# A change to a kernel

A Trainium2 kernel in raw Bass. Each change is traced through the code before it is run; then its result is given, and at the end why.

## The inputs

From the reference program:

~~~python
D_MODEL = 1024
BATCH = 1
SEQ = 2048
DEPTH = 1
D_G = D_MODEL // 4
N_GROUPS = 5
D_MIX = N_GROUPS * D_G
N_SUB = 4
HEAD_DIM = D_G // N_SUB
CONV_A = 3
CONV_D = 31
CHUNK = 128
POOL_WINDOWS = (2, 4, 8, 16)
MEM_LEN = 256
LN_EPS = 1e-5
DEEPNORM_ALPHA = (2.0 * DEPTH) ** 0.25
DEEPNORM_BETA = (8.0 * DEPTH) ** -0.25
SPLIT_SIZES = (D_G, D_G, D_G, D_G, D_G, D_G, D_G, D_G, D_G, D_MIX)
D_IN = sum(SPLIT_SIZES)
SPLIT_OFFSETS = tuple(int(o) for o in np.cumsum(SPLIT_SIZES)[:-1])
N_META = 16
GRID_W = 64
Q_BLOCK = 128
ROPE_THETA = 10000.0
MLA_HEADS = 4
Q_LORA = 256
KV_LORA = 128
NOPE_DIM = 128
ROPE_DIM = 64
V_DIM = 128
QK_DIM = NOPE_DIM + ROPE_DIM
GQA_HEADS = 4
GQA_KV_HEADS = 2
GQA_DIM = 128
AXIAL_HALF = GQA_DIM // 2
MLA_WIDTH = MLA_HEADS * V_DIM
GQA_WIDTH = GQA_HEADS * GQA_DIM
MIX_WIDTH = MLA_WIDTH + GQA_WIDTH
IN_SPLITS = (Q_LORA, KV_LORA, ROPE_DIM, GQA_HEADS * GQA_DIM, GQA_KV_HEADS * GQA_DIM, GQA_KV_HEADS * GQA_DIM)
IN_COLS = sum(IN_SPLITS)
def setup_inputs(seed=0):
    out = dict(first_inputs(seed))
    for name, value in second_inputs(seed + 1).items():
        if name != "x":
            out[name + "_2"] = value
    return out
def setup_inputs(seed=0):
    import zlib
    import numpy as np
    out = dict(_drawn_inputs(seed))
    spreads = {}
    factors = {'sg_ln_g': 5.808,
     'sg_ln_b': 6.113,
     'sg_b': 3.312,
     'pool_scale': 2.736,
     'cc_dw_b': 3.941,
     'cc_ln_g': 3.944,
     'cc_ln_b': 3.445,
     'g_q_gqa_2': 3.469,
     'g_k_gqa_2': 3.15,
     'b_router_2': 3.089,
     'b_gate_up_2': 8.0,
     'b_down_2': 6.446,
     'ln2_b_2': 2.85}
    for name, (base, spread) in spreads.items():
        noise = np.random.default_rng([zlib.crc32(name.encode()), seed]).standard_normal(out[name].shape)
        drawn = base * np.exp(spread * noise) if base else spread * noise
        out[name] = __import__('jax').numpy.asarray(drawn.astype(out[name].dtype))
    for name, factor in factors.items():
        out[name] = (out[name] * factor).astype(out[name].dtype)
    return out
~~~

## The kernel

This version passes the check below. Parts that the changes do not touch are left out, as marked.

~~~python
import itertools
from contextlib import ExitStack, nullcontext
import numpy as np
import concourse.bass as bass
from concourse import mybir
ALU = mybir.AluOpType
ACT = mybir.ActivationFunctionType
AX = mybir.AxisListType.X
F32 = mybir.dt.float32
F32R = mybir.dt.float32r
I32 = mybir.dt.int32
U32 = mybir.dt.uint32
S = 2048
D = 1024
# ... lines 15 to 25 left out
SQK_M = 192 ** -0.5
SQK_G = 128 ** -0.5
PC_CONVA, PC_DW, PC_DWB, PC_CLG, PC_CLB, PC_PS, PC_GQA, PC_GKV = 0, 6, 68, 70, 72, 74, 76, 78
# ... lines 29 to 46 left out
        self.sem = since.sem if since else nc.alloc_semaphore(name)
# ... lines 48 to 59 left out
        self.sem = since.sem if since else nc.alloc_semaphore(name)
# ... lines 61 to 66 left out
class Gate:
    def __init__(self, nc):
        self.over = {e: nc.alloc_semaphore(f"over_{e}") for e in ("pe", "dve", "act", "pool", "sp")}
# ... lines 70 to 79 left out
    nc.sync.sem_inc(G.over["sp"], 1)
    for eng in (nc.tensor, nc.vector, nc.scalar, nc.gpsimd, nc.sync):
# ... lines 82 to 88 left out
def mixer_stage(nc, A, banks, yTd, ident, eps_ln, ctx):
    M = Stage()
    M.A, M.yTd, M.ident, M.eps = A, yTd, ident, eps_ln
    def sb(name, shape, dt=F32):
        return ctx.enter_context(nc.sbuf_tensor("m_" + name, shape, dt))
    M.raw = sb("raw", [128, 3, 2048])
    M.xh = sb("xh", [128, 2, 8, CH], F32R)
    M.xl = sb("xl", [128, 2, 8, CH], F32R)
    M.wh = sb("wh", [128, 2, 8, 256], F32R)
    M.wl = sb("wl", [128, 2, 8, 256], F32R)
# ... lines 99 to 138 left out
    def pair(*k):
        return [k + (0,), k + (1,)]
# ... lines 141 to 143 left out
    for c in range(4):
# ... lines 145 to 156 left out
        def lows(k):
            return [("lo",) + u + (i,) for u in units_behind(M, c, k) for i in range(2)]
# ... lines 159 to 204 left out
    sp, A = nc.sync, M.A
# ... lines 206 to 240 left out
        b, _, before = bank[key]
# ... lines 242 to 288 left out
    def project(c, k, between=None):
# ... lines 290 to 368 left out
def mixer_act(nc, M):
    act, ps, v, a, A = nc.scalar, M.ps, M.v, M.a, M.A
# ... lines 371 to 380 left out
    def product(*key):
        act.wait_ge(*filled(M, key))
        return ps[M.bank[key][0]]
    def high(u):
        kind, c, k = u
        n = M.place[u]
        act.wait_ge(M.rawld[n % 3].sem, 16 * (n // 3 + 1))
        if kind == "x" and c >= 2:
            act.wait_ge(*filled(M, ("p", c - 2, 13, 1)))
        if kind == "w" and M.turn_of[u] >= 2:
            act.wait_ge(*filled(M, ("p",) + M.groups[M.turn_of[u] - 2][1:] + (1,)))
        for i, (r, hi, lo) in enumerate(split_halves(M, u)):
            act.copy(hi, r).then_inc(*a.step("hi", *u, i))
# ... lines 394 to 401 left out
    def weigh(c, m):
# ... lines 403 to 405 left out
        for h in range(4):
            p = ps[M.bank[("s", c, m, h % 2)][0]]
            t = act.activation(M.pe_[:, h, :], p[:, (h // 2) * 256:(h // 2 + 1) * 256], ACT.Exp,
                               bias=nb[:, h:h + 1], scale=0.125, accum_out=sm[:, h:h + 1])
# ... lines 410 to 422 left out
    def gate(c, k, behind):
# ... lines 424 to 434 left out
    for c in range(4):
# ... lines 436 to 496 left out
        for j in range(2):
            act.activation(M.acc[:, j, :], M.acc[:, j, :], ACT.Silu, bias=M.pc[:, PC_CLB + j:PC_CLB + j + 1],
                           scale=M.pc[:, PC_CLG + j:PC_CLG + j + 1]).then_inc(*a.step("silu", c, j))
# ... lines 500 to 520 left out
def mixer_dve(nc, M):
    dve, ps, v, a, g = nc.vector, M.ps, M.v, M.a, M.g
    st, pc = M.st, M.pc
    def product(*key):
        dve.wait_ge(*filled(M, key))
        return ps[M.bank[key][0]]
# ... lines 527 to 538 left out
    def window(c, j):
# ... lines 540 to 543 left out
        for i in range(2):
            lo = 64 * i
            src = (M.tmp2, M.tmp3)[j][:, i, :]
# ... lines 547 to 556 left out
    def low(u):
        for i, (r, hi, lo) in enumerate(split_halves(M, u)):
            dve.wait_ge(*a.at("hi", *u, i))
            dve.tensor_tensor(lo, r, hi.bitcast(F32), ALU.subtract).then_inc(*v.step("lo", *u, i))
    def lows(c, k):
        for u in units_behind(M, c, k):
            low(u)
# ... lines 564 to 666 left out
            dve.tensor_tensor(M.yT[:, 2 + j, :], M.yT[:, 2 + j, :], M.tmp[:, j, :], ALU.mult).then_inc(*v.step("gu", c, j))
# ... lines 668 to 674 left out
def mixer_pool(nc, M):
# ... lines 676 to 680 left out
    def sums(c, j):
# ... lines 682 to 684 left out
        src, w = M.Ct[:, j, :], 1
        for i in range(2 if j == 0 else 4):
# ... lines 687 to 690 left out
            src = out
# ... lines 692 to 706 left out
def join_stage(nc, A, banks, yTd, h0d, w2r, eps_ln, since, ctx):
    J = Stage()
    J.A, J.yTd, J.h0d, J.w2r, J.eps = A, yTd, h0d, w2r, eps_ln
    def sb(name, shape, dt=F32):
        return ctx.enter_context(nc.sbuf_tensor("j_" + name, shape, dt))
# ... lines 712 to 722 left out
    first = [("y", i, q) for i in range(2) for q in range(2)] + [("wo", k) for k in range(10)]
# ... lines 724 to 726 left out
    for i in range(17):
        now, back = i < 16, i >= 1
# ... lines 729 to 748 left out
def join_sync(nc, J):
    sp, A = nc.sync, J.A
    def rows(i):
        if i >= 2:
            sp.wait_ge(*J.v.at("y", i - 2, 1))
        lo = i % 2 * 128
        sp.dma_start(J.yr[:, i % 2], J.yTd[i // 2, :, :, lo:lo + 128]).then_inc(*J.yld[i % 2].more())
# ... lines 756 to 786 left out
        b, _, before = J.bank[("out", i, n)]
# ... lines 788 to 814 left out
def join_act(nc, J):
# ... lines 816 to 819 left out
    def high(i):
        act.wait_ge(J.yld[i % 2].sem, 16 * (i // 2 + 1))
        if i >= 2:
            act.wait_ge(*filled(J, ("out", i - 2, 1)))
        for q in range(2):
            act.copy(J.yh[:, i % 2, 5 * q:5 * q + 5].rearrange("p a b -> p (a b)"),
                     J.yr[:, i % 2, 5 * q:5 * q + 5].rearrange("p a b -> p (a b)")).then_inc(*a.step("y", i, q))
# ... lines 827 to 843 left out
def join_dve(nc, J):
    dve, v, a, g = nc.vector, J.v, J.a, J.g
    def low(i):
        for q in range(2):
            dve.wait_ge(*a.at("y", i, q))
            dve.tensor_tensor(J.yl[:, i % 2, 5 * q:5 * q + 5].rearrange("p a b -> p (a b)"),
                              J.yr[:, i % 2, 5 * q:5 * q + 5].rearrange("p a b -> p (a b)"),
                              J.yh[:, i % 2, 5 * q:5 * q + 5].rearrange("p a b -> p (a b)").bitcast(F32), ALU.subtract).then_inc(*v.step("y", i, q))
# ... lines 852 to 887 left out
            dve.tensor_tensor(y, y, J.LN[:, 1, :], ALU.add).then_inc(*v.step("first", i - 1, 1))
# ... lines 889 to 896 left out
def join_pool(nc, J):
    pool, g, v = nc.gpsimd, J.g, J.v
    pool.wait_ge(J.lnld.sem, J.lnld.n)
    def scale(i, q, x):
        n = NM if i < 0 else 128
        pool.wait_ge(*v.at("ts", i, q))
        pool.tensor_tensor(x, x, J.LN[0:n, 2 * q, :], ALU.mult).then_inc(*g.step("mul", i, q))
        if q:
            pool.wait_ge(*g.at("mul", i, q))
            pool.tensor_tensor(x, x, J.LN[0:n, 3, :], ALU.add).then_inc(*g.step("add", i, q))
# ... lines 907 to 916 left out
def project_stage(nc, A, banks, h0d, qTd, kTd, vd, w2r, early, ident, eps_rms, since, ctx):
    P = Stage()
    P.A, P.h0d, P.qTd, P.kTd, P.vd, P.ident, P.eps = A, h0d, qTd, kTd, vd, ident, eps_rms
    def sb(name, shape, dt=F32):
        return ctx.enter_context(nc.sbuf_tensor("p_" + name, shape, dt))
# ... lines 922 to 970 left out
    sp, A = nc.sync, P.A
# ... lines 972 to 1008 left out
def project_pe(nc, P):
    pe, ps, v, a, g, ident = nc.tensor, P.ps, P.v, P.a, P.g, P.ident
    def opened(*key):
        b, _, before = P.bank[key]
# ... lines 1013 to 1020 left out
        for hf in range(2):
# ... lines 1022 to 1106 left out
    def product(*key):
        act.wait_ge(*filled(P, key))
        return ps[P.bank[key][0]]
# ... lines 1110 to 1113 left out
        for hf in range(2):
# ... lines 1115 to 1124 left out
        before = None
# ... lines 1126 to 1178 left out
def project_dve(nc, P):
# ... lines 1180 to 1182 left out
    def low(lo, src, hi):
        return dve.tensor_tensor(lo, src, hi.bitcast(F32), ALU.subtract)
    def turn(n):
# ... lines 1186 to 1188 left out
        for hf in range(2):
            ks = slice(4 * hf, 4 * hf + 4)
# ... lines 1191 to 1254 left out
    pool, g, v, A = nc.gpsimd, P.g, P.v, P.A
# ... lines 1256 to 1292 left out
            def sb(name, shape, dt=F32):
                return life.enter_context(nc.sbuf_tensor("a_" + name, shape, dt))
# ... lines 1295 to 1309 left out
        for to, h in ((self.K0, 0), (self.KR, 4)):
            sp.dma_start(to[:, :, 15 * 128:S].bitcast(F32), kTd[:, h, :, 15 * 128:S].rearrange("z p n -> p z n")).then_inc(*on.more())
def attend_stage(nc, A, banks, qTd, kTd, vd, od, ident, early, ctx):
    P = Stage()
    P.early = early
    P.qTd, P.kTd, P.vd, P.od, P.ident = qTd, kTd, vd, od, ident
    def sb(name, shape, dt=F32):
        return ctx.enter_context(nc.sbuf_tensor("a_" + name, shape, dt))
# ... lines 1318 to 1355 left out
    P.first = Loads(nc, "a_first")
# ... lines 1357 to 1362 left out
    G, z = (m - 5) // 4, (m - 5) % 4
    return G, list(range(4 * z, 4 * z + 4)) + ([16] if z == 3 else [])
def attend_sync(nc, P):
    sp, qTd, kTd, vd = nc.sync, P.qTd, P.kTd, P.vd
# ... lines 1367 to 1401 left out
    for G in range(P.N // 4):
# ... lines 1403 to 1412 left out
def attend_pe(nc, P):
    pe, ps, v, a, ident = nc.tensor, P.ps, P.v, P.a, P.ident
    def opened(*key):
        b, _, before = P.bank[key]
# ... lines 1417 to 1419 left out
    def scores(m, c):
        h, i = P.steps[m]
        lo, w = SCW[c]
        qs = slice(i * 128, (i + 1) * 128)
# ... lines 1424 to 1469 left out
        G, tiles = value_tiles(m)
# ... lines 1471 to 1481 left out
def attend_act(nc, P):
    act, ps, v, a = nc.scalar, P.ps, P.v, P.a
    for m in range(P.N + 6):
# ... lines 1485 to 1492 left out
        if m < P.N:
            scale = SQK_M if P.steps[m][0] < 4 else SQK_G
# ... lines 1495 to 1553 left out
class Route:
    def __init__(self, nc):
        self.raw = nc.alloc_sbuf_tensor("r_raw", [128, 2, 8, 512], F32)
        self.raw_full = [nc.alloc_semaphore(f"r_raw_full{i}") for i in range(2)]
        self.tab = nc.alloc_sbuf_tensor("r_tab", [5, GT + 1], I32)
        self.ngr = self.tab[0:1, GT:GT + 1]
def route_stage(nc, A, banks, h0d, od, h1d, sumd, tabd, R, ident, eps_ln, eps_rms, since, ctx):
    P = Stage()
    P.A, P.h0d, P.od, P.h1d, P.sumd, P.tabd, P.R, P.ident, P.eps_ln, P.eps_rms = A, h0d, od, h1d, sumd, tabd, R, ident, eps_ln, eps_rms
    def sb(name, shape, dt=F32):
        return ctx.enter_context(nc.sbuf_tensor("o_" + name, shape, dt))
# ... lines 1565 to 1572 left out
    P.before = sb("before", [128, 128])
# ... lines 1574 to 1578 left out
    P.pair = sb("pair", [128, 16, 4, 2], I32)
    P.slot = sb("slot", [128, 16, 4], U32)
# ... lines 1581 to 1587 left out
    P.hT = sb("hT", [128, 2, 8, 128])
# ... lines 1589 to 1616 left out
    for i in range(18):
        now, nxt, back, far = i < 16, i + 1 < 16, 1 <= i < 17, i >= 2
# ... lines 1619 to 1644 left out
    sp, A, v = nc.sync, P.A, P.v
# ... lines 1646 to 1673 left out
def route_pe(nc, P):
    pe, ps, v, a, g, ident = nc.tensor, P.ps, P.v, P.a, P.g, P.ident
    pe.wait_ge(P.const.sem, P.const.n)
    def opened(*key):
        b, _, before = P.bank[key]
# ... lines 1679 to 1683 left out
        for hf in range(2):
# ... lines 1685 to 1688 left out
    def project(i, n):
        p, f = opened("pj", i, n)
        if n == 0:
            pe.wait_ge(*v.at("to", i, 1))
# ... lines 1693 to 1701 left out
        for hf in range(2):
# ... lines 1703 to 1734 left out
    pe.transpose(p[0:5, 0:128], P.gt[:, 8:13], ident[:]).then_inc(f, 1)
def route_act(nc, P):
    act, ps, v, a = nc.scalar, P.ps, P.v, P.a
    def product(*key):
        act.wait_ge(*filled(P, key))
        return ps[P.bank[key][0]]
    def norms(i):
# ... lines 1742 to 1745 left out
        for hf in range(2):
# ... lines 1747 to 1750 left out
        act.activation(z[:, 2:4], z[:, 0:2], ACT.Sqrt, bias=P.eps_rms[:], scale=1.0 / 512).then_inc(*a.step("sd", i))
    def turn_o(i):
        for hf in range(2):
# ... lines 1754 to 1756 left out
            act.copy(P.oTh[:, i % 2, 4 * hf:4 * hf + 4, :].rearrange("p a b -> p (a b)"), p[:, :]).then_inc(*a.step("toh", i, hf))
    for k in range(8):
        act.wait_ge(P.wold[k % 5].sem, 16 * (k // 5 + 1))
        act.copy(P.woh[:, k, :], P.stage[k % 5]).then_inc(*a.step("wo", k))
# ... lines 1761 to 1763 left out
    for i in range(18):
        if i + 1 < 16:
            turn_o(i + 1)
        if 1 <= i < 17:
            for hf in range(2):
# ... lines 1769 to 1771 left out
                act.copy(P.hT[:, (i - 1) % 2, 4 * hf:4 * hf + 4, :].rearrange("p a b -> p (a b)"), p[:, :]).then_inc(*a.step("th", i - 1, hf))
        if i < 16:
            act.wait_ge(*v.at("ag", i))
            act.activation(P.sl_[:, 14:15], P.sl_[:, 13:14], ACT.Sqrt, bias=P.eps_ln[:], scale=1.0).then_inc(*a.step("lsd", i))
        if i + 2 < 16:
            norms(i + 2)
        if 1 <= i < 17:
            ex = P.ex[:, (i - 1) % 2]
            act.wait_ge(*v.at("neg", i - 1))
            act.activation(ex[:, 0:4], ex[:, 0:4], ACT.Exp, bias=ex[:, 4:5], scale=1.0, accum_out=ex[:, 5:6]).then_inc(*a.step("exp", i - 1))
def route_dve(nc, P):
    dve, ps, v, a, g, R = nc.vector, P.ps, P.v, P.a, P.g, P.R
    def product(*key):
        dve.wait_ge(*filled(P, key))
        return ps[P.bank[key][0]]
    def link(ins, *name):
        ins.then_inc(*v.step(*name))
        dve.wait_ge(*v.at(*name))
# ... lines 1790 to 1798 left out
    dve.tensor_copy(P.pair[:, :, :, 0], P.tokid[:].unsqueeze(2).to_broadcast([128, 16, 4])).then_inc(*v.step("ids"))
# ... lines 1800 to 1806 left out
        for hf in range(2):
# ... lines 1808 to 1810 left out
    def turn_o(i):
        for hf in range(2):
            ks = slice(4 * hf, 4 * hf + 4)
            dve.wait_ge(*a.at("toh", i, hf))
            dve.tensor_tensor(P.oTl[:, i % 2, ks, :].rearrange("p a b -> p (a b)"), ps[P.bank[("to", i, hf)][0]][:, :],
                              P.oTh[:, i % 2, ks, :].rearrange("p a b -> p (a b)").bitcast(F32), ALU.subtract).then_inc(*v.step("to", i, hf))
# ... lines 1817 to 1840 left out
        link(dve.scalar_tensor_tensor(out=P.sf[:], in0=P.idf[:, i, :], scalar=float(CAP), in1=P.pos[:, i, :],
                                      op0=ALU.mult, op1=ALU.add), "sf", i)
        link(dve.tensor_copy(P.slot[:, i, :], P.sf[:]), "slot", i)
# ... lines 1844 to 1859 left out
        link(dve.tensor_scalar(P.pair[:, i, :, 1].bitcast(F32), ex[:, 0:4], ex[:, 6:7], 1.0 / ALPHA, ALU.mult, ALU.mult), "gate", i)
# ... lines 1861 to 1899 left out
    for j, src in enumerate((P.erow[:], nb, gexc, exc, cnt[:, 0, :])):
# ... lines 1901 to 1915 left out
def route_pool(nc, P):
    pool, A, v, g, R = nc.gpsimd, P.A, P.v, P.g, P.R
# ... lines 1918 to 1928 left out
    for i in range(18):
# ... lines 1930 to 1934 left out
            pool.tensor_tensor(x, x, P.LN[:, 1, :], ALU.add).then_inc(*g.step("add", i))
        if i >= 2:
            pool.wait_ge(*v.at("slot", i - 2))
            if i == 2:
                pool.wait_ge(P.tab0.sem, P.tab0.n)
            for k in range(4):
                pool.indirect_dma_start(out=P.tabd, out_offset=bass.IndirectOffsetOnAxis(ap=P.slot[:, i - 2, k:k + 1], axis=0),
                                        in_=P.pair[:, i - 2, k, :], in_offset=None).then_inc(*P.scat.more())
    pool.wait_ge(P.scat.sem, P.scat.n)
def experts_stage(nc, A, banks, h1d, sumd, tabd, R, ident, ctx):
    E = Stage()
    E.A, E.h1d, E.sumd, E.tabd, E.R, E.ident = A, h1d, sumd, tabd, R, ident
    def sb(name, shape, dt=F32):
        return ctx.enter_context(nc.sbuf_tensor("e_" + name, shape, dt))
    def sem(name):
        return nc.alloc_semaphore("e_" + name)
# ... lines 1951 to 1966 stand in the diff
    E.gate = sb("gate", [128, 512])
# ... lines 1968 to 1981 stand in the diff
    E.g_full, E.g_free = sems("g_full", 5), sems("g_free", 5)
    E.bias_in, E.l_in = sem("bias_in"), sem("l_in")
    E.glu, E.sig, E.a_full, E.a_hi = sem("glu"), sem("sig"), sem("a_full"), sem("a_hi")
    E.out_full, E.y_full, E.out_free = sems("out_full", 4), sems("y_full", 4), sems("out_free", 4)
    E.own_in, E.own_full, E.summed = sem("own_in"), sem("own_full"), sem("summed")
    E.dv, E.warmed = sem("dv"), sem("warmed")
    return E
def take(eng, s, n=1):
    eng.wait_ge(s, n)
    eng.sem_inc(s, -n)
def product_bank(c, b):
# ... lines 1993 to 2001 stand in the diff
    n = len(widths) // 2
    with eng.If(m <= widths[n - 1]):
        by_width(eng, m, program, widths[:n])
    with eng.If(m > widths[n - 1]):
        by_width(eng, m, program, widths[n:])
def present(eng, r, b):
    return eng.If(r > b) if b else nullcontext()
SWIGLU_ALPHA = 1.702
def groups(E, eng):
# ... lines 2011 to 2036 stand in the diff
        for c in range(6):
            if c == 0:
                take(sp, E.bg_free)
                bias(en)
            if c == 2:
                take(sp, E.bd_free)
                sp.dma_start(E.bd[:], A["bdn"][bass.ds(e, 1), :].broadcast_to([128, 1024])).then_inc(E.bd_full, 16)
# ... lines 2044 to 2064 stand in the diff
            pool.indirect_dma_start(out=E.sumd, out_offset=bass.IndirectOffsetOnAxis(ap=E.own[:, b, 0:1], axis=0),
                                    in_=E.Y[:, b, :], in_offset=None, compute_op=ALU.add).then_inc(E.summed, 16)
            pool.wait_ge(E.summed, blk * 16 + (16 * b + 16))
            pool.sem_inc(E.out_free[b], 1)
    names = ("r1", "row1", "blk1", "r2", "blk2")
    kept = {n: pool.alloc_register("e_" + n) for n in names}
    fetched = [pool.alloc_register(f"e_fetched{b}") for b in range(4)]
    for x in list(kept.values()) + fetched:
        pool.reg_mov(x, 0)
    with pool.Fori(0, pool.value_load(E.R.ngr, min_val=1, max_val=GT - 4) + 2) as q:
        r = entry(E, pool, 1, q, 0, 4)
        row = entry(E, pool, 2, q, 0, NE * CAP - 512)
        r1, row1, blk1, r2, blk2 = (pool.snap(kept[n], min_val=0, max_val=m)
                                    for n, m in zip(names, (4, NE * CAP - 512, 4 * GT, 4, 4 * GT)))
# ... lines 2079 to 2087 stand in the diff
        with pool.If(r1 > 0):
# ... lines 2089 to 2096 stand in the diff
    pe, ident = nc.tensor, E.ident
    for s in E.hx_free:
        pe.sem_inc(s, 1)
    pe.sem_inc(E.w_free, 1)
# ... lines 2101 to 2155 stand in the diff
        with present(pe, first, b):
            rows(b, 0)
            rows(b, 1)
# ... lines 2159 to 2209 stand in the diff
        t = act.activation(y, y, ACT.Copy, scale=E.own[:, b, 1:2].bitcast(F32))
# ... lines 2211 to 2317 stand in the diff
        if c == 4:
            take(dve, E.out_free[b])
        dve.scalar_tensor_tensor(out=E.Y[:, b, (c - 4) * 512:(c - 3) * 512], in0=E.G[g][:, :], scalar=1.0 / SWIGLU_ALPHA, in1=E.bd[:, (c - 4) * 512:(c - 3) * 512],
                                 op0=ALU.mult, op1=ALU.add).then_inc(E.out_full[b], 1)
        over(E.g_free[g])
    was, ahead, wide = dve.alloc_register("e_was"), dve.alloc_register("e_ahead"), dve.alloc_register("e_wide")
    dve.reg_mov(was, 0)
    first = entry(E, dve, 1, 0, 1, 4)
    dve.reg_mov(ahead, first)
    dve.reg_mov(wide, entry(E, dve, 4, 0, 0, 512))
    dve.memset(E.one[:], 0.0).then_inc(E.dv, 1)
    take(dve, E.dv)
    for c in range(4):
        dve.memset(E.one[:, 4 * c + 2:4 * c + 4], 1.0).then_inc(E.dv, 1)
    take(dve, E.dv, 4)
# ... lines 2333 to 2367 stand in the diff
    for b in range(4):
        with dve.If(left > b):
            outcome(5, b)
def norm_stage(nc, A, sumd, out, eps, since, ctx):
    C = Stage()
    C.A, C.sumd, C.out, C.eps = A, sumd, out, eps
    def sb(name, shape, dt=F32):
        return ctx.enter_context(nc.sbuf_tensor("c_" + name, shape, dt))
    C.LN = sb("LN", [128, 2, 1024])
    C.y = sb("y", [128, 6, 1024])
    C.o = sb("o", [128, 4, 1024])
# ... lines 2379 to 2396 left out
    sp = nc.sync
# ... lines 2398 to 2410 left out
def norm_act(nc, C):
# ... lines 2412 to 2414 left out
    for i in range(17):
        if i < 16:
            z = C.st[:, i % 3, :]
            act.wait_ge(*v.at("ag", i))
            act.activation(z[:, 14:15], z[:, 13:14], ACT.Sqrt, bias=C.eps[:], scale=1.0).then_inc(*a.step("sd", i))
        if i >= 1:
# ... lines 2421 to 2424 left out
            act.activation(C.o[:, (i - 1) % 4], C.y[:, (i - 1) % 6], ACT.Identity, bias=z[:, 16:17], scale=z[:, 15:16]).then_inc(*a.step("norm", i - 1))
def norm_dve(nc, C):
    dve, v, a = nc.vector, C.v, C.a
    def link(ins, *name):
        ins.then_inc(*v.step(*name))
        dve.wait_ge(*v.at(*name))
# ... lines 2431 to 2448 left out
            dve.tensor_tensor(o, o, C.LN[:, 1, :], ALU.add).then_inc(*v.step("add", i - 2))
# ... lines 2450 to 2456 left out
def build(nc, A, out):
    ident = nc.alloc_sbuf_tensor("ident", [128, 128], F32)
    banks = Banks(nc)
    G = Gate(nc)
    eps_ln, eps_rms, eps_sum = (G.junk[:, j:j + 1] for j in (5, 6, 7))
    h0d = nc.dram_tensor("h0d", (L, D), F32).ap()
# ... lines 2463 to 2466 left out
    od = nc.dram_tensor("od", (S, D), F32).ap()
    h1d = nc.dram_tensor("h1d", (S + 128, D), F32).ap()
    sumd = nc.dram_tensor("sumd", (S + 128, D), F32).ap()
    tabd = nc.dram_tensor("tabd", (NE * CAP, 2), I32).ap()
    ready = nc.alloc_semaphore("ready")
    nc.sync.dma_start(ident[:], A["ident"]).then_inc(ready, 16)
# ... lines 2473 to 2476 left out
    for eng in (nc.tensor, nc.vector, nc.scalar, nc.gpsimd):
        eng.wait_ge(ready, 20)
# ... lines 2479 to 2514 left out
    R = Route(nc)
    with ExitStack() as ctx:
        T = route_stage(nc, A, banks, h0d, od, h1d, sumd, tabd, R, ident, eps_ln, eps_rms, P, ctx)
# ... lines 2518 to 2524 left out
        E = experts_stage(nc, A, banks, h1d, sumd, tabd, R, ident, ctx)
# ... lines 2526 to 2537 left out
def host_arrays(x, mem, w_in, conv_a_w, sg_ln_g, sg_ln_b, sg_w, sg_b, pool_w, pool_scale, cc_dw_w, cc_dw_b,
# ... lines 2539 to 2547 left out
    A = {}
# ... lines 2549 to 2556 left out
    bd = np.zeros((128, 2, 128), pool_w.dtype)
# ... lines 2558 to 2562 left out
    A["pc"] = np.ascontiguousarray(np.concatenate(
        [cols(conv_a_w[0]), cols(cc_dw_w[0]), cols(cc_dw_b[0]), cols(cc_ln_g[0]), cols(cc_ln_b[0]),
         cols(pool_scale[0]), cols(g_q_a_2[0]), cols(g_kv_a_2[0])], axis=1))
    for n, v in (("sg_ln_g", sg_ln_g), ("sg_ln_b", sg_ln_b), ("ln_g", ln_g), ("ln_b", ln_b),
                 ("g_q_gqa_2", g_q_gqa_2), ("g_k_gqa_2", g_k_gqa_2), ("ln1_g_2", ln1_g_2), ("ln1_b_2", ln1_b_2),
                 ("ln2_g_2", ln2_g_2), ("ln2_b_2", ln2_b_2), ("b_router_2", b_router_2)):
        A[n] = v[0]
    A["g_o"] = np.concatenate([g_o_mla_2[0], g_o_gqa_2[0]])
    A["ln_emb_g_2"], A["ln_emb_b_2"] = ln_emb_g_2, ln_emb_b_2
    A["meta"] = meta_tokens_2
    A["w2"] = kp(w_in_2[0])
    A["wqb"] = kp(w_q_b_2[0])
# ... lines 2575 to 2582 stand in the diff
    return A
def shape_constants():
    C = {}
    f = np.float32
    C["onm"] = np.full((128, 128), 1.0 / 256, f)
    i = np.arange(128)
    C["tri"] = (i[:, None] <= i[None, :]).astype(f)
    C["ident"] = np.eye(128, dtype=f)
    C["before"] = (i[:, None] < i[None, :]).astype(f)
    prc = np.zeros((128, 2, 17), f)
    for g, w in enumerate((2, 4, 8, 16)):
        lo = 64 * (g % 2)
        prc[lo:lo + 64, g // 2, 0:16] = f(1) / np.minimum(np.arange(16) + 1, w).astype(f)
        prc[lo:lo + 64, g // 2, 16] = 1.0 / w
    C["prc"] = prc
    t = np.arange(S)
    pos = np.concatenate([t + NM, np.arange(NM)])
    row = np.concatenate([t // 64, np.full(NM, -1)])
# ... lines 2601 to 2608 left out
    R = np.concatenate([c1, c1, -s1, s1, cr, cr, cc, cc, -sr, sr, -sc, sc], axis=1)
# ... lines 2610 to 2625 left out
    A = {k[3:]: nc.dram_tensor(k, v.shape, _mybir.dt.from_np(v.dtype), kind="ExternalInput").ap()
         for k, v in arrays.items()}
# ... lines 2628 to 2631 left out
~~~

## The check

Each version is built for the chip and then run in the instruction-level simulator with its race detector on. The run must end, and the outputs must be finite and agree with the reference within bounds. A version can fail by a data race, a semaphore race, a deadlock, NaN or inf, wrong values, a read of memory that it has not written, or a refusal by the build. The simulator fills memory that was never written with NaN and refuses most reads of bytes that still belong to an earlier tile. The race detector takes semaphore waits and drains, with what follows from them, as order. Queue order serves between TensorE's matmuls and transposes, except in the row-tile case below; on another engine it does not order a compute instruction's write after an earlier compute instruction's read, whatever the distance. It also counts as data races, when nothing orders them, two engines on one PSUM bank and 32-partition quadrant, reads included; two matmuls from different row tiles of one tiling mode into one bank and quadrant; and two Pool instructions in which different Q7 cores both read or both write the same 16 partitions, the cores being counted from each operand's start partition. A wait on an engine's compute instruction covers its earlier compute instructions. Most reads of SBUF or PSUM bytes last written under another tensor's name are refused, padding included.

## Change 1, to the kernel above

~~~diff
--- before.py
+++ after.py
@@ -1951,16 +1951,16 @@
     def sems(name, n):
         return [sem(f"{name}{i}") for i in range(n)]
     E.G, E.T = banks.ap[0:5], banks.ap[5:8]
-    E.raw = R.raw
-    E.wh = sb("wh", [128, 2, 8, 512], F32R)
-    E.wl = sb("wl", [128, 2, 8, 512], F32R)
+    E.raw = R.raw[:].rearrange("p c k n -> p c (k n)")
+    E.wh = sb("wh", [128, 2, 2048], F32R)
+    E.wl = sb("wl", [128, 2, 2048], F32R)
     E.bg = sb("bg", [16, 128])
     E.bgT = sb("bgT", [128, 16])
     E.one = sb("one", [128, 16])
     E.bd = sb("bd", [128, 1024])
     E.idx = sb("idx", [128, 4, 2], I32)
     E.own = sb("own", [128, 4, 2], I32)
-    E.hx = sb("hx", [128, 3, 1024])
+    E.hx = sb("hx", [128, 4, 1024])
     E.hT = sb("hT", [128, 2, 8, 512], F32R)
     E.aTh = sb("aTh", [128, 8, 512], F32R)
     E.aTl = sb("aTl", [128, 8, 512], F32R)
@@ -1968,14 +1968,14 @@
     E.up = sb("up", [128, 2, 512])
     E.Y = sb("Y", [128, 4, 1024])
     E.junk = sb("junk", [128, 8])
-    E.raw_full, E.raw_free = R.raw_full, sems("raw_free", 2)
+    E.raw_full, E.raw_in, E.raw_free = R.raw_full, sem("raw_in"), sem("raw_free")
     E.hi_full = sem("hi_full")
     E.w_full, E.w_free = sem("w_full"), sem("w_free")
     E.bg_full, E.bg_free = sem("bg_full"), sem("bg_free")
     E.bd_full, E.bd_free = sem("bd_full"), sem("bd_free")
     E.idx_full = sem("idx_full")
     E.rows_in = sems("rows_in", 4)
-    E.hx_full, E.hx_free = sems("hx_full", 3), sems("hx_free", 3)
+    E.hx_full, E.hx_free = sems("hx_full", 4), sems("hx_free", 4)
     E.t_full, E.t_hi, E.t_free = sems("t_full", 3), sems("t_hi", 3), sems("t_free", 3)
     E.hT_full = sems("hT_full", 4)
     E.aT_full, E.bias_full = sem("aT_full"), sem("bias_full")
@@ -1993,9 +1993,10 @@
     return b if b or c % 2 == 0 else 4
 def rows_bank(b, hf):
     return (2 * b + hf) % 3
-WIDTHS = range(128, 513, 32)
-BOTH = 224
-def by_width(eng, m, program, widths=WIDTHS):
+WIDTHS = (128, 192, 256, 320, 384, 448, 512)
+TAKEN = (128, 192, 256, 384, 512)
+BOTH = 192
+def by_width(eng, m, program, widths):
     if len(widths) == 1:
         program(widths[0])
         return
@@ -2011,26 +2012,20 @@
     return eng.Fori(0, eng.value_load(E.R.ngr, min_val=1, max_val=GT - 1))
 def entry(E, eng, row, q, lo, hi):
     return eng.value_load(E.R.tab[row:row + 1, bass.ds(q, 1)], min_val=lo, max_val=hi)
-def between(eng, c, b, r, rn, bias, rows, k):
-    if k in (2, 6) and c == 4:
-        with eng.If(rn > b):
-            rows(b, k // 4)
-    if k == 4 and c == 5 and b == 0:
-        bias()
-    if k == 6 and c == 5 and b == 0:
-        for j in range(1, 4):
-            with eng.If(r <= j):
-                with eng.If(rn > j):
-                    rows(j, 0)
-                    rows(j, 1)
 def experts_sync(nc, E):
     sp, A = nc.sync, E.A
+    def landed(c):
+        take(sp, E.raw_full[c % 2], 16)
+        sp.sem_inc(E.raw_in, 1)
     def weights(c, src):
-        take(sp, E.raw_free[c % 2])
-        sp.dma_start(E.raw[:, c % 2].rearrange("p k n -> p (k n)"), src).then_inc(E.raw_full[c % 2], 16)
+        take(sp, E.raw_free)
+        sp.dma_start(E.raw[:, c % 2], src).then_inc(E.raw_full[c % 2], 16)
+        landed(c)
     def bias(e):
         sp.dma_start(E.bg[:], A["bgu"][bass.ds(e, 1), :].rearrange("o (t p) -> (o t) p", p=128)).then_inc(E.bg_full, 16)
     bias(entry(E, sp, 0, 0, 0, NE - 1))
+    landed(0)
+    landed(1)
     with groups(E, sp) as q:
         e = entry(E, sp, 0, q, 0, NE - 1)
         en = entry(E, sp, 0, q + 1, 0, NE - 1)
@@ -2044,21 +2039,20 @@
             d = (c + 2) % 6
             src = A["wgu"][bass.ds(e if c < 2 else en, 1), d] if d < 4 else A["wdn"][bass.ds(e, 1), d - 4]
             weights(d, src.rearrange("o p n -> p (o n)"))
-    take(sp, E.raw_full[1], 16)
 def experts_pool(nc, E):
     pool = nc.gpsimd
     def places(row):
         return E.tabd[bass.ds(row, 512), :].rearrange("(j p) o -> p j o", p=128)
     def gather(r, b):
         with pool.If(r > b):
-            take(pool, E.hx_free[b % 3])
-            pool.indirect_dma_start(out=E.hx[:, b % 3, :], out_offset=None, in_=E.h1d,
+            take(pool, E.hx_free[b])
+            pool.indirect_dma_start(out=E.hx[:, b, :], out_offset=None, in_=E.h1d,
                                     in_offset=bass.IndirectOffsetOnAxis(ap=E.idx[:, b, 0:1], axis=0)).then_inc(E.rows_in[b], 16)
             pool.reg_mov(fetched[b], pool.snap(fetched[b], min_val=0, max_val=16 * GT) + 16)
     def gathered(r, b):
         with pool.If(r > b):
             pool.wait_ge(E.rows_in[b], pool.snap(fetched[b], min_val=16, max_val=16 * GT))
-            pool.sem_inc(E.hx_full[b % 3], 1)
+            pool.sem_inc(E.hx_full[b], 1)
     def add(r, blk, b):
         with pool.If(r > b):
             take(pool, E.y_full[b])
@@ -2079,9 +2073,9 @@
         pool.dma_start(E.idx[:], places(row), allow_slow_non_contiguous=True).then_inc(E.idx_full, 16)
         pool.wait_ge(E.idx_full, q * 16 + 16)
         blk = entry(E, pool, 3, q, 0, 4 * GT)
-        for b in range(3):
+        for b in range(4):
             gather(r, b)
-        for b in range(3):
+        for b in range(4):
             gathered(r, b)
         for b in range(4):
             add(r2, blk2, b)
@@ -2089,8 +2083,6 @@
             pool.dma_start(E.own[:], places(row1), allow_slow_non_contiguous=True).then_inc(E.own_in, 16)
             pool.wait_ge(E.own_in, q * 16)
             pool.sem_inc(E.own_full, 1)
-        gather(r, 3)
-        gathered(r, 3)
         for n, value in zip(names, (r, row, blk, r1, blk1)):
             pool.reg_mov(kept[n], value)
 def experts_pe(nc, E):
@@ -2101,55 +2093,61 @@
     def rows(b, hf):
         t = rows_bank(b, hf)
         if hf == 0:
-            take(pe, E.hx_full[b % 3])
+            take(pe, E.hx_full[b])
         take(pe, E.t_free[t])
         for k in range(4):
-            x = pe.transpose(E.T[t][:, k * 128:(k + 1) * 128], E.hx[:, b % 3, (4 * hf + k) * 128:(4 * hf + k + 1) * 128], ident[:])
+            x = pe.transpose(E.T[t][:, k * 128:(k + 1) * 128], E.hx[:, b, (4 * hf + k) * 128:(4 * hf + k + 1) * 128], ident[:])
         x.then_inc(E.t_full[t], 1)
     def bias():
         take(pe, E.bg_full, 16)
         take(pe, E.t_free[2])
         pe.transpose(E.T[2][:, 0:16], E.bg[:, :], ident[0:16, 0:16]).then_inc(E.bias_full, 1)
     def gate_up(v):
-        for c, j, z in itertools.product(range(4), range(2), range(2)):
-            g = 2 * j + z
-            first = j == z == 0
+        for b in range((v + 127) // 128):
+            take(pe, E.hT_full[b])
+        with pe.Fori(0, 4):
+            for j, z in itertools.product(range(2), range(2)):
+                p = E.G[2 * j + z]
+                take(pe, E.g_free[2 * j + z])
+                both = p[:, :].rearrange("p (y n) -> p y n", y=2)[:, :, 0:min(v, 256)]
+                for k in range(8):
+                    if z == 0 and k % 4 == 0:
+                        take(pe, E.w_full)
+                    wh, wl = (w[:, j, (2 * k + z) * 128:(2 * k + z + 1) * 128] for w in (E.wh, E.wl))
+                    if v <= BOTH:
+                        t = pe.matmul(both, wh, E.hT[:, :, k, 0:v], start=(k == 0), stop=False)
+                    else:
+                        t = pe.matmul(p[:, 0:v], wh, E.hT[:, 0, k, 0:v], start=(k == 0), stop=False)
+                    if z == 0 and k == 0:
+                        t.then_inc(E.w_free, 1)
+                    if v > BOTH:
+                        pe.matmul(p[:, 0:v], wh, E.hT[:, 1, k, 0:v], start=False, stop=False)
+                    t = pe.matmul(p[:, 0:v], wl, E.hT[:, 0, k, 0:v], start=False, stop=(k == 7))
+                t.then_inc(E.g_full[2 * j + z], 1)
+    def down(c, h, b, rn):
+        g = product_bank(c, b)
+        if h == 0:
             take(pe, E.g_free[g])
-            if c == 0 and first:
-                for b in range((v + 127) // 128):
-                    take(pe, E.hT_full[b])
-            f = slice(256 * z + 128 * j, 256 * z + 128 * j + 128)
-            both = E.G[g][:, :].rearrange("p (y n) -> p y n", y=2)[:, :, 0:min(v, 256)]
-            for k in range(8):
-                if first and k % 2 == 0:
-                    take(pe, E.w_full)
-                wh, wl = E.wh[:, c % 2, k, f], E.wl[:, c % 2, k, f]
-                if v <= BOTH:
-                    t = pe.matmul(both, wh, E.hT[:, :, k, 0:v], start=(k == 0), stop=False)
-                else:
-                    t = pe.matmul(E.G[g][:, 0:v], wh, E.hT[:, 0, k, 0:v], start=(k == 0), stop=False)
-                if first and k == 0:
-                    t.then_inc(E.w_free, 1)
-                if v > BOTH:
-                    pe.matmul(E.G[g][:, 0:v], wh, E.hT[:, 1, k, 0:v], start=False, stop=False)
-                t = pe.matmul(E.G[g][:, 0:v], wl, E.hT[:, 0, k, 0:v], start=False, stop=(k == 7))
-            t.then_inc(E.g_full[g], 1)
-    def down(c, b, r, rn):
-        g = product_bank(c, b)
-        take(pe, E.g_free[g])
-        n = 0
-        for k in range(8):
+        n = 2 * (c - 4) + h
+        for k in range(4):
             if b == 0 and k % 2 == 0:
                 take(pe, E.w_full)
-            if b == 0 and c == 4 and k in (0, 6, 7):
+            if b == 0 and k == 0 and c == 4:
+                take(pe, E.aT_full, 2 if h else 4)
+            if b == 0 and k >= 2 and n == 1:
                 take(pe, E.aT_full)
-            between(pe, c, b, r, rn, bias, rows, k)
-            for x, y in ((E.aTh, E.wh), (E.aTh, E.wl), (E.aTl, E.wh)):
-                t = pe.matmul(E.G[g][:, :], x[:, k, b * 128:(b + 1) * 128], y[:, c % 2, k, :], start=(n == 0), stop=(n == 23))
-                if n == 0 and b == 0:
+            if b == 0 and k == 0 and n == 2:
+                bias()
+            if b == 0 and k % 2 == 1:
+                with pe.If(rn > n):
+                    rows(n, k // 2)
+            for m, (x, y) in enumerate(((E.aTh, E.wh), (E.aTh, E.wl), (E.aTl, E.wh))):
+                t = pe.matmul(E.G[g][:, :], x[:, 4 * h + k, b * 128:(b + 1) * 128], y[:, h, k * 512:(k + 1) * 512],
+                              start=(h == k == m == 0), stop=(h == 1 and k == 3 and m == 2))
+                if b == k == m == 0:
                     t.then_inc(E.w_free, 1)
-                n += 1
-        t.then_inc(E.g_full[g], 1)
+        if h:
+            t.then_inc(E.g_full[g], 1)
     first = entry(E, pe, 1, 0, 1, 4)
     bias()
     for b in range(4):
@@ -2159,51 +2157,48 @@
     with groups(E, pe) as q:
         r = entry(E, pe, 1, q, 1, 4)
         rn = entry(E, pe, 1, q + 1, 0, 4)
-        by_width(pe, entry(E, pe, 4, q, 0, 512), gate_up)
-        for c in (4, 5):
+        by_width(pe, entry(E, pe, 4, q, 0, 512), gate_up, WIDTHS)
+        for c, h in itertools.product((4, 5), range(2)):
             for b in range(4):
                 with present(pe, r, b):
-                    down(c, b, r, rn)
+                    down(c, h, b, rn)
 def experts_act(nc, E):
     act = nc.scalar
     act.wait_ge(E.warmed, 1)
-    def rows(b, hf):
-        t = rows_bank(b, hf)
-        take(act, E.t_full[t])
-        act.copy(E.hT[:, 0, 4 * hf:4 * hf + 4, b * 128:(b + 1) * 128],
-                 E.T[t][:, :].rearrange("p (k n) -> p k n", k=4)).then_inc(E.t_hi[t], 1)
-    def bias():
-        pass
-    def high(n, i):
+    slot = act.alloc_register("e_slot")
+    def rows(b, rn):
+        with act.If(rn > b):
+            for hf in range(2):
+                t = rows_bank(b, hf)
+                take(act, E.t_full[t])
+                act.copy(E.hT[:, 0, 4 * hf:4 * hf + 4, b * 128:(b + 1) * 128],
+                         E.T[t][:, :].rearrange("p (k n) -> p k n", k=4)).then_inc(E.t_hi[t], 1)
+    def high(h, i, raw):
         if i == 0:
-            take(act, E.raw_full[n % 2], 16)
+            if h == 0:
+                take(act, E.raw_in)
             take(act, E.w_free)
-        act.copy(E.wh[:, n % 2, 2 * i:2 * i + 2, :].rearrange("p k n -> p (k n)"),
-                 E.raw[:, n % 2, 2 * i:2 * i + 2, :].rearrange("p k n -> p (k n)")).then_inc(E.hi_full, 1)
-    def pair(c, j, v, n, quarters):
-        y = E.up[:, j, 0:v]
-        if v <= BOTH:
-            for z, to in ((0, E.gate[:, 0:v]), (1, y)):
-                take(act, E.g_full[2 * j + z])
-                act.activation(to, E.G[2 * j + z][:, 256:256 + v], ACT.Identity,
-                               bias=E.bgT[:, 4 * c + 2 * z + j:4 * c + 2 * z + j + 1], scale=1.0).then_inc(E.l_in, 1)
-        high(n, quarters[0])
-        take(act, E.glu)
-        act.activation(E.gate[:, 0:v], E.gate[:, 0:v], ACT.Silu, scale=SWIGLU_ALPHA).then_inc(E.sig, 1)
-        for i in quarters[1:]:
-            high(n, i)
-        take(act, E.a_full)
-        act.copy(E.aTh[:, 2 * c + j, 0:v], y).then_inc(E.a_hi, 1)
+        x = slice(1024 * i, 1024 * i + 1024)
+        act.copy(E.wh[:, h, x], raw[:, 2048 * h + 1024 * i:2048 * h + 1024 * i + 1024]).then_inc(E.hi_full, 1)
     def gate_up(v):
-        for c in range(5):
-            if c:
-                pair(c - 1, 1, v, c + 1, (0, 1))
-            else:
-                high(c + 1, 0)
-                high(c + 1, 1)
-            if c < 4:
-                high(c + 1, 2)
-                pair(c, 0, v, c + 1, (3,))
+        act.reg_mov(slot, 1)
+        with act.Fori(0, 4) as c:
+            now = act.snap(slot, min_val=0, max_val=1)
+            raw = E.raw[:, bass.ds(now, 1), :].rearrange("p o n -> p (o n)")
+            for j in range(2):
+                y = E.up[:, j, 0:v]
+                if v <= BOTH:
+                    for z, to in ((0, E.gate[:, 0:v]), (1, y)):
+                        take(act, E.g_full[2 * j + z])
+                        act.activation(to, E.G[2 * j + z][:, 256:256 + v], ACT.Identity,
+                                       bias=E.bgT[:, bass.ds(c * 4 + (2 * z + j), 1)], scale=1.0).then_inc(E.l_in, 1)
+                high(j, 0, raw)
+                take(act, E.glu)
+                act.activation(E.gate[:, 0:v], E.gate[:, 0:v], ACT.Silu, scale=SWIGLU_ALPHA).then_inc(E.sig, 1)
+                high(j, 1, raw)
+                take(act, E.a_full)
+                act.copy(E.aTh[:, bass.ds(c * 2 + j, 1), 0:v].rearrange("p o n -> p (o n)"), y).then_inc(E.a_hi, 1)
+            act.reg_mov(slot, now * -1 + 1)
     def scale(c, b):
         take(act, E.out_full[b])
         y = E.Y[:, b, (c - 4) * 512:(c - 3) * 512]
@@ -2211,107 +2206,101 @@
         if c == 5:
             t.then_inc(E.y_full[b], 1)
     first = entry(E, act, 1, 0, 1, 4)
-    for i in range(4):
-        high(0, i)
+    for i in range(2):
+        high(0, i, E.raw[:, 0])
     for b in range(4):
-        with present(act, first, b):
-            rows(b, 0)
-            rows(b, 1)
+        rows(b, first)
     with groups(E, act) as q:
         act.activation(E.junk[0:1, 7:8], E.junk[0:1, 6:7], ACT.Silu)
+        for i in range(2):
+            high(1, i, E.raw[:, 0])
         r = entry(E, act, 1, q, 1, 4)
         rn = entry(E, act, 1, q + 1, 0, 4)
         take(act, E.bias_in)
-        by_width(act, entry(E, act, 4, q, 0, 512), gate_up)
-        for c in (4, 5):
-            if c == 5:
-                take(act, E.own_full)
-                for b in range(4):
-                    with present(act, r, b):
-                        scale(4, b)
-            for i in range(4):
-                between(act, c, 0, r, rn, bias, rows, 2 * i)
-                if c == 5 or i >= 2:
-                    high((c + 1) % 6, i)
-            for b in range(4):
-                with present(act, r, b):
-                    if b > 0:
-                        for k in (2, 6):
-                            between(act, c, b, r, rn, bias, rows, k)
-                    if c == 5:
-                        scale(5, b)
+        by_width(act, entry(E, act, 4, q, 0, 512), gate_up, TAKEN)
+        rows(0, rn)
+        for i in range(2):
+            high(0, i, E.raw[:, 1])
+        rows(1, rn)
+        for i in range(2):
+            high(1, i, E.raw[:, 1])
+        take(act, E.own_full)
+        for b in range(4):
+            with present(act, r, b):
+                scale(4, b)
+        rows(2, rn)
+        for i in range(2):
+            high(0, i, E.raw[:, 0])
+        rows(3, rn)
+        for b in range(4):
+            with present(act, r, b):
+                scale(5, b)
 def experts_dve(nc, E):
     dve, junk = nc.vector, E.junk
     for s in E.g_free + E.t_free + E.out_free:
         dve.sem_inc(s, 1)
     dve.memset(junk[0:1, 6:7], 0.0).then_inc(E.warmed, 1)
+    slot = dve.alloc_register("e_place")
     def link(ins):
         ins.then_inc(E.dv, 1)
         take(dve, E.dv)
-    cell = {s: i for i, s in enumerate(E.raw_free + E.hT_full + E.hx_free + E.g_free + [E.bg_free, E.bd_free])}
+    cell = {s: i for i, s in enumerate([E.raw_free] + E.hT_full + E.hx_free + E.g_free + [E.bd_free])}
     def over(s):
         p, k = 32 * (cell[s] % 4), cell[s] // 4
         dve.memset(junk[p:p + 1, k:k + 1], 0.0).then_inc(s, 1)
     def low(lo, src, hi):
         return dve.tensor_tensor(lo, src, hi.bitcast(F32), ALU.subtract)
-    def rows(b, hf):
-        t = rows_bank(b, hf)
-        take(dve, E.t_hi[t])
-        ks, qs = slice(4 * hf, 4 * hf + 4), slice(b * 128, (b + 1) * 128)
-        low(E.hT[:, 1, ks, qs], E.T[t][:, :].rearrange("p (k n) -> p k n", k=4), E.hT[:, 0, ks, qs]).then_inc(E.t_free[t], 1)
-        if hf:
+    def rows(b, rn):
+        with dve.If(rn > b):
+            for hf in range(2):
+                t = rows_bank(b, hf)
+                take(dve, E.t_hi[t])
+                ks, qs = slice(4 * hf, 4 * hf + 4), slice(b * 128, (b + 1) * 128)
+                low(E.hT[:, 1, ks, qs], E.T[t][:, :].rearrange("p (k n) -> p k n", k=4), E.hT[:, 0, ks, qs]).then_inc(E.t_free[t], 1)
             over(E.hT_full[b])
-            over(E.hx_free[b % 3])
+            over(E.hx_free[b])
     def bias():
         take(dve, E.bias_full)
         link(dve.tensor_tensor(E.bgT[:], E.T[2][:, 0:16], E.one[:], ALU.add))
         dve.sem_inc(E.t_free[2], 1)
         dve.sem_inc(E.bg_free, 1)
         dve.sem_inc(E.bias_in, 1)
-    def lows(n, i):
+    def lows(h, i, raw):
         take(dve, E.hi_full)
-        low(E.wl[:, n % 2, 2 * i:2 * i + 2, :].rearrange("p k n -> p (k n)"),
-            E.raw[:, n % 2, 2 * i:2 * i + 2, :].rearrange("p k n -> p (k n)"),
-            E.wh[:, n % 2, 2 * i:2 * i + 2, :].rearrange("p k n -> p (k n)")).then_inc(E.w_full, 1)
-        if i == 3:
-            over(E.raw_free[n % 2])
-    def pair(c, j, v, n, quarters):
-        p, q = E.G[2 * j], E.G[2 * j + 1]
-        bg, bu = E.bgT[:, 4 * c + j:4 * c + j + 1], E.bgT[:, 4 * c + 2 + j:4 * c + 3 + j]
-        x, y = E.gate[:, 0:v], E.up[:, j, 0:v]
-        if v <= BOTH:
-            for part, b in ((x, p), (y, q)):
-                take(dve, E.l_in)
-                dve.tensor_tensor(part, part, b[:, 0:v], ALU.add).then_inc(E.dv, 1)
-            take(dve, E.dv, 2)
-            dve.tensor_scalar(x, x, 7.0, None, ALU.min).then_inc(E.glu, 1)
-            link(dve.tensor_scalar(y, y, 8.0, None, ALU.min))
-        else:
-            take(dve, E.g_full[2 * j])
-            dve.tensor_scalar(x, p[:, 0:v], bg, 7.0, ALU.add, ALU.min).then_inc(E.glu, 1)
-            take(dve, E.g_full[2 * j + 1])
-            link(dve.tensor_scalar(y, q[:, 0:v], bu, 8.0, ALU.add, ALU.min))
-        dve.sem_inc(E.g_free[2 * j], 1)
-        dve.sem_inc(E.g_free[2 * j + 1], 1)
-        lows(n, quarters[0])
-        take(dve, E.sig)
-        dve.scalar_tensor_tensor(out=y, in0=y, scalar=-6.0, in1=x, op0=ALU.max, op1=ALU.mult).then_inc(E.a_full, 1)
-        for i in quarters[1:]:
-            lows(n, i)
-        take(dve, E.a_hi)
-        t = low(E.aTl[:, 2 * c + j, 0:v], y, E.aTh[:, 2 * c + j, 0:v])
-        if 2 * c + j >= 5:
-            t.then_inc(E.aT_full, 1)
+        x = slice(1024 * i, 1024 * i + 1024)
+        low(E.wl[:, h, x], raw[:, 2048 * h + 1024 * i:2048 * h + 1024 * i + 1024], E.wh[:, h, x]).then_inc(E.w_full, 1)
+        if h == i == 1:
+            over(E.raw_free)
     def gate_up(v):
-        for c in range(5):
-            if c:
-                pair(c - 1, 1, v, c + 1, (0, 1))
-            else:
-                lows(c + 1, 0)
-                lows(c + 1, 1)
-            if c < 4:
-                lows(c + 1, 2)
-                pair(c, 0, v, c + 1, (3,))
+        dve.reg_mov(slot, 1)
+        with dve.Fori(0, 4) as c:
+            now = dve.snap(slot, min_val=0, max_val=1)
+            raw = E.raw[:, bass.ds(now, 1), :].rearrange("p o n -> p (o n)")
+            for j in range(2):
+                p, q = E.G[2 * j], E.G[2 * j + 1]
+                x, y = E.gate[:, 0:v], E.up[:, j, 0:v]
+                if v <= BOTH:
+                    for part, b in ((x, p), (y, q)):
+                        take(dve, E.l_in)
+                        dve.tensor_tensor(part, part, b[:, 0:v], ALU.add).then_inc(E.dv, 1)
+                    take(dve, E.dv, 2)
+                    dve.tensor_scalar(x, x, 7.0, None, ALU.min).then_inc(E.glu, 1)
+                    link(dve.tensor_scalar(y, y, 8.0, None, ALU.min))
+                else:
+                    take(dve, E.g_full[2 * j])
+                    dve.tensor_scalar(x, p[:, 0:v], E.bgT[:, bass.ds(c * 4 + j, 1)], 7.0, ALU.add, ALU.min).then_inc(E.glu, 1)
+                    take(dve, E.g_full[2 * j + 1])
+                    link(dve.tensor_scalar(y, q[:, 0:v], E.bgT[:, bass.ds(c * 4 + (2 + j), 1)], 8.0, ALU.add, ALU.min))
+                dve.sem_inc(E.g_free[2 * j], 1)
+                dve.sem_inc(E.g_free[2 * j + 1], 1)
+                lows(j, 0, raw)
+                take(dve, E.sig)
+                dve.scalar_tensor_tensor(out=y, in0=y, scalar=-6.0, in1=x, op0=ALU.max, op1=ALU.mult).then_inc(E.a_full, 1)
+                lows(j, 1, raw)
+                take(dve, E.a_hi)
+                ah, al = (a[:, bass.ds(c * 2 + j, 1), 0:v].rearrange("p o n -> p (o n)") for a in (E.aTh, E.aTl))
+                low(al, y, ah).then_inc(E.aT_full, 1)
+            dve.reg_mov(slot, now * -1 + 1)
     def outcome(c, b):
         g = product_bank(c, b)
         take(dve, E.g_full[g])
@@ -2333,35 +2322,37 @@
     link(dve.memset(E.gate[:], 0.0))
     for x in (E.aTh, E.aTl):
         link(dve.tensor_copy(x[:], E.gate[:].unsqueeze(1).to_broadcast([128, 8, 512])))
-    for i in range(4):
-        lows(0, i)
+    for i in range(2):
+        lows(0, i, E.raw[:, 0])
     bias()
     for b in range(4):
-        with present(dve, first, b):
-            rows(b, 0)
-            rows(b, 1)
+        rows(b, first)
     with groups(E, dve) as q:
         left, r = dve.snap(was, min_val=0, max_val=4), dve.snap(ahead, min_val=1, max_val=4)
         for b in range(4):
             with dve.If(left > b):
                 outcome(5, b)
         over(E.bd_free)
-        by_width(dve, dve.snap(wide, min_val=0, max_val=512), gate_up)
+        for i in range(2):
+            lows(1, i, E.raw[:, 0])
+        by_width(dve, dve.snap(wide, min_val=0, max_val=512), gate_up, TAKEN)
         rn = entry(E, dve, 1, q + 1, 0, 4)
         dve.reg_mov(wide, entry(E, dve, 4, q + 1, 0, 512))
-        for c in (4, 5):
-            if c == 4:
-                take(dve, E.bd_full, 16)
-            for i in range(4):
-                between(dve, c, 0, r, rn, bias, rows, 2 * i)
-                if c == 5 or i >= 2:
-                    lows((c + 1) % 6, i)
-            for b in range(4 if c == 4 else 0):
-                with present(dve, r, b):
-                    if b > 0:
-                        for k in (2, 6):
-                            between(dve, c, b, r, rn, bias, rows, k)
-                    outcome(c, b)
+        rows(0, rn)
+        for i in range(2):
+            lows(0, i, E.raw[:, 1])
+        rows(1, rn)
+        take(dve, E.bd_full, 16)
+        for b in range(4):
+            with present(dve, r, b):
+                outcome(4, b)
+        for i in range(2):
+            lows(1, i, E.raw[:, 1])
+        bias()
+        rows(2, rn)
+        for i in range(2):
+            lows(0, i, E.raw[:, 0])
+        rows(3, rn)
         dve.reg_mov(was, r)
         dve.reg_mov(ahead, rn)
     left = dve.snap(was, min_val=0, max_val=4)
@@ -2575,8 +2566,8 @@
     A["wkvb"] = w_kv_b_2[0]
     A["wo2"] = kp(w_o_2[0])
     A["wr"] = kp(w_router_2[0])
-    gu = w_gate_up_2[0].reshape(32, 8, 128, 4, 256, 2)
-    A["wgu"] = np.ascontiguousarray(gu.transpose(0, 3, 2, 1, 5, 4)).reshape(32, 4, 128, 4096)
+    gu = w_gate_up_2[0].reshape(32, 8, 128, 4, 2, 128, 2)
+    A["wgu"] = np.ascontiguousarray(gu.transpose(0, 3, 2, 4, 1, 6, 5)).reshape(32, 4, 128, 4096)
     A["bgu"] = np.ascontiguousarray(b_gate_up_2[0].reshape(32, 4, 256, 2).transpose(0, 1, 3, 2)).reshape(32, 2048)
     A["wdn"] = np.ascontiguousarray(w_down_2[0].reshape(32, 8, 128, 2, 512).transpose(0, 3, 2, 1, 4)).reshape(32, 2, 128, 4096)
     A["bdn"] = b_down_2[0]
~~~

### Trace

1. Hunks in order.
   - `experts_stage`: `E.raw` becomes an AP view [128,2,4096] of `R.raw`. `wh`/`wl` become [128,2,2048] (32 KiB to 16 KiB each), `hx` grows from 3 to 4 slots, `raw_free` becomes one semaphore, and `raw_in` is new.
   - Widths: PE uses `WIDTHS`, ACT and DVE use `TAKEN`, and `BOTH` is 192.
   - SP: `landed` waits for `raw_full` and passes it on to `raw_in`.
   - Pool: gathers all 4 blocks first.
   - PE: `gate_up` is a hardware loop over c; `down` runs by halves h, with b inside.
   - ACT/DVE: loops with a `slot` register, dynamic `bgT`/`aTh`/`aTl` slices, and a new down-phase order.
   - Host: `wgu` is laid out as e,c,p,j,k,z,n.

2. Space. `wh` and `wl` save 32 KiB together and `hx` adds 4 KiB, so the total shrinks. `cell` holds 1+4+4+5+1 = 15 entries, so k is at most 3 in `junk`, clear of column 6. `bg_free` has left `cell`, and it is raised by `dve.sem_inc(E.bg_free, 1)`.

3. Layout. With j outermost, half j is 2048 wide and tile (k,z) starts at (2k+z)*128. That matches `w[:, j, (2 * k + z) * 128:...]`. High/low piece i=0 covers indices 0..7, so k<4; PE takes `w_full` at k=0 and k=4 with z=0. In `down`, half h holds k=4h..4h+3 at 512 each, piece i holds two of them, and the takes fall at k=0,2. `bgT` column 4c+2z+j agrees on both engines. All consistent.

4. Does the raw ring keep step? Chunk n sits in slot n%2. `slot` starts at 1, so c=0..3 read slots 1,0,1,0 for chunks 1..4. Chunk 5 is `raw[:,1]` and next chunk 0 is `raw[:,0]`, whose second half is read at the next group's start. Releases per group are chunk 0 (start), 1..4 (loop), 5: six. SP takes six, loading 2,3,4,5,0',1'; each load follows the release of its own slot's old chunk. `raw_in` is taken at h=0 for 1,2,3,4,5,0', one per landed load. ACT's raw reads precede `over(E.raw_free)` through `hi_full`. The ring holds.

5. May a weight half be overwritten early? Number the halves H0..H11. ACT's `high` of Hn takes the `w_free` raised on H(n-1)'s first matmul. The Trainium skill's TensorE page says matmuls complete in program order, so H(n-2), which had the same buffer, is finished. DVE's `wl` write follows `hi_full`, hence the same wait.

6. Can the loop lock? At c=0,j=0 ACT wants H1's first matmul; PE needs `g_free[2]` and `w_full` from `lows(1,...)`, both present. At j=1 it wants H2's; that needs `g_free[0]`, raised before `lows(0,0)`. At c=3,j=1 it wants H8's, where PE does `take(pe, E.aT_full, 4)`; the lows for chunks 0..6 are already issued, so 4 arrive. Total takes are 4 (H8), 2 (H9), then 1+1 at k=2,3 of H9: eight, equal to eight increments, and each precedes the use of its own k.

7. Down phase. PE orders rows(0) in H8, rows(1) in H9, bias then rows(2) in H10, rows(3) in H11. T banks are 0,1 / 2,0 / bias 2 / 1,2 / 0,1.
   - ACT: rows0, high H10, rows1, high H11, own, scale4, rows2, high H0', rows3, scale5.
   - DVE: rows0, lows H10, rows1, outcome4, lows H11, bias, rows2, lows H0', rows3.
   - H10's k=3 wants T2 freed by DVE `bias()`, which needs outcome(4) (`g_full` after H9) and `hi_full` of H11, which needs only H10's first matmul. That matmul precedes the block.
   - H11's k=3 wants T1 from rows(2): ACT gets there after scale4, which needs outcome(4) and `own_full`.
   - scale5 needs outcome(5), at DVE's next group start, before any `lows(1,...)`. No cycle.

8. Pool. Iteration q gathers group q; `hx_free[b]` comes from rows(b) of group q-1, issued during group q-2. It then adds group q-2, whose `y_full` needs only DVE's start of group q-1, and then supplies own for q-1. outcome(4) of q-1 wants `out_free` from that same add. No part of this waits on group q-1's down phase, so all four gathers first are safe.

9. PSUM accumulation. The partial sums of b=0..3 stay open across h in banks 0/4,1,2,3, one group per bank. Start is `h == k == m == 0` and `g_free` is taken at h=0 only. Transposes go to banks 5..7. No `first_mm` touches another open group's bank. `down`'s frees balance: bank 0 by outcome(4,0), bank 4 by outcome(5,0), 1..3 by each outcome.

10. Reads before writes on DVE/ACT. `gate` is rewritten after `a_hi` or `a_full`, each following the multiply that read it. `up[:, j]` was last read by `low(al, y, ah)` one c earlier; the pair between waits `a_hi`, caused by a later DVE multiply, and that covers it. For v<=192 ACT writes `up` after that pair's `a_full`. `aTh` is written after ACT's group-start `high(1,...)`, whose `w_free` comes from H0 and covers all old down matmuls. `bgT` is rewritten after `bias_full`, downstream of PE's `aT_full` takes. `hT` is written after a transpose behind all gate_up matmuls.

11. Widths differ: for m in 257..320 PE writes 320 columns, while DVE reads `p[:, 0:384]`. Is that a harmful read? Columns 320..383 are tokens past m. The bank carries older values; by the PSUM page `first_mm` clears bits, not data. `ALU.min` 7 and 8 with max -6 bound finite leftovers, and those positions belong to rows past the real count, which already carried stale `aT`. After one group with down work the banks hold full 512-column sums. For the first group the content comes from earlier stages through the same `banks.ap`; their lines are partly left out, though printed ones fill whole banks (`p[:, :]` copies). At v<=192 both engines have equal widths, and 448 to 512 behaves like 320.

12. Operand legality. Dynamic `ds` slices give [128,1] bias and scalar operands and a [128,v] output, with partitions from dim 0. `both` is at most 2*192 columns in one bank, with y step 256. `now * -1 + 1` stays in 0..1 and uses the snapped copy. Whether the builder takes register offsets in a bias operand is not shown by any printed line; the Trainium skill does not say. Same-bank ACT/DVE reads at v<=192 are split by `l_in`.

13. Weighing. Buffer, semaphore and order chains close for the first, middle and last trips. The riskiest new access is DVE's 384-wide read of a 320-wide product; it is closed by the clamps, plus whole-bank writes from down and earlier stages. Next is the register-offset operand. The forecast is that the version should pass.

Verdict before the run: it passes the check (chance of passing: 77 in 100).

### Result

The version passed the check. It also gave the right result on a Trainium2 chip.

## Why change 1 passed

A near version deadlocked:

~~~text
DeadlockException: Deadlock detected!
simulate(): machine quiescent with 5 timeline(s) still parked — deadlock:
  Core 0: DVE waits for ACT, ACT waits for PE, PE waits for DVE.
  The program has branches, so an instruction said to be still to come may never run.
  Core 0: DVE is stuck at I-31860 (EventSemaphore, just before kernel.py:2252): e_t_hi2 (Sem205) is 0 and must be >= 1. ACT I-30847 (TensorCopy, kernel.py:2174) adds 1 on each pass of its loop, and ACT is stuck in that loop at I-30889; 1 more instruction would add to it.
[cut]
~~~

From that version to this one:

~~~diff
--- before.py
+++ after.py
@@ -2137,9 +2137,9 @@
             if b == 0 and k >= 2 and n == 1:
                 take(pe, E.aT_full)
+            if b == 0 and k == 0 and n == 2:
+                bias()
             if b == 0 and k % 2 == 1:
                 with pe.If(rn > n):
                     rows(n, k // 2)
-            if b == 0 and k == 2 and n == 2:
-                bias()
             for m, (x, y) in enumerate(((E.aTh, E.wh), (E.aTh, E.wl), (E.aTl, E.wh))):
                 t = pe.matmul(E.G[g][:, :], x[:, 4 * h + k, b * 128:(b + 1) * 128], y[:, h, k * 512:(k + 1) * 512],
@@ -2349,6 +2349,6 @@
         for i in range(2):
             lows(1, i, E.raw[:, 1])
+        bias()
         rows(2, rn)
-        bias()
         for i in range(2):
             lows(0, i, E.raw[:, 0])
~~~

The tightest place is transpose bank 2 in the third down half. `rows_bank` returns `(2 * b + hf) % 3`, so `rows(2, 0)` uses bank 1 and `rows(2, 1)` uses bank 2, the bank that `bias()` also uses. PE runs `bias()` at `k == 0 and n == 2`, before both row halves, and DVE calls `bias()` before `rows(2, rn)`. Both engines therefore use bank 2 in the same order, and `dve.sem_inc(E.t_free[2], 1)` arrives before `rows(2, 1)` takes it.

In the near version PE ran `rows(2, 0)` at k=1, `bias()` at k=2 and `rows(2, 1)` at k=3, while DVE ran all of `rows(2, rn)` first. With rn > 2, PE's second half waited for the `t_free[2]` that only DVE's `bias()` gives. DVE waited in `rows` for `t_hi[2]`, and ACT for `t_full[2]`. The message names `e_t_hi2` at 0 and the ring DVE, ACT, PE. The part shown prints neither ACT's nor PE's semaphore; `t_full[2]` and `t_free[2]` are read from the order of the calls in the code.

The deciding rule comes from the code: a one-slot bank must be handed over in the same order by producer and consumers.

The trace in hindsight. The forecast was right. Step 7 decided it: it listed banks "2,0 / bias 2 / 1,2", placed DVE's `bias()` before rows2, and followed H10's k=3 to the `t_free[2]` that `bias()` gives. Recounted, the banks, the eight `aT_full` increments against 4+2+1+1 takes, the six raw releases and the 15 entries of `cell` all agree with the code. One clause of step 11 is too broad: a group's down work fills only the banks of its present blocks, so with three blocks or fewer `down` never writes bank 3. Step 11 rested partly on left-out lines for what the banks hold before the first group; the passing check, which fails on a read of memory that the kernel has not written, settles that for this input. Step 12 left register offsets in bias and scalar operands open; the build took them, and the chip run was right as well.

To carry over. When a half-by-half transpose pipeline shares a PSUM bank with a bias transpose, list each bank's uses in issue order on PE and on the engine that frees it. Check that no consumer must finish a pair of halves before the handover that the pair's second half needs.
